# A change to a kernel

A Trainium2 kernel in raw Bass. Each change is traced through the code before it is run; then its result is given, and at the end why.

## The inputs

From the reference program:

~~~python
D_MODEL = 1024
BATCH = 1
SEQ = 2048
DEPTH = 1
D_MIX = D_MODEL
D_RET = D_MIX // 2
D_POOL = D_MIX - D_RET
RET_HEADS = 8
RET_HEAD_DIM = D_RET // RET_HEADS
RET_CHUNK = 128
ROPE_BASE = 10000.0
POOL_WINDOWS = (2, 4, 8, 16)
POOL_GROUPS = len(POOL_WINDOWS)
POOL_GROUP_DIM = D_POOL // POOL_GROUPS
D_IN_PROJ = 4 * D_RET + D_POOL
N_EXPERTS = 32
TOP_K = 4
D_EXPERT = D_MODEL
SWIGLU_LIMIT = 7.0
SWIGLU_ALPHA = 1.702
PLE_DIM = 256
NORM_EPS = 1e-5
GN_EPS = 1e-5
D_MIX_2 = D_MODEL
ATTN_WIDTH = D_MIX_2 // 2
SSM_WIDTH = D_MIX_2 - ATTN_WIDTH
QK_NOPE_DIM = 128
QK_ROPE_DIM = 64
V_HEAD_DIM = 128
N_ATTN_HEADS = ATTN_WIDTH // V_HEAD_DIM
Q_RANK = D_MODEL // 4
KV_RANK = D_MODEL // 8
ROPE_THETA = 10000.0
Q_BLOCK = 128
SSM_GROUP_CH = 16
SSM_GROUPS = SSM_WIDTH // SSM_GROUP_CH
SSM_STATE = 64
DT_MIN = 1e-3
DT_MAX = 1e-1
EPS = 1e-6
SPLITS = (Q_RANK, KV_RANK, QK_ROPE_DIM, ATTN_WIDTH, SSM_WIDTH, SSM_WIDTH)
D_IN = sum(SPLITS)
_drawn_inputs = setup_inputs
def setup_inputs(seed=0):
    out = dict(first_inputs(seed))
    for name, value in second_inputs(seed + 1).items():
        if name != "x":
            out[name + "_2"] = value
    return out
def setup_inputs(seed=0):
    import zlib
    import numpy as np
    out = dict(_drawn_inputs(seed))
    spreads = {}
    factors = {'expert_b_gate_up': 4.244,
     'expert_b_down': 3.424,
     'norm_ple_w': 37.163,
     's5_lam_re_2': 200.0,
     'b_glu_2': 8.0,
     's5_lam_im_2': 30.176,
     's5_log_dt_2': 31.552,
     's5_b_re_2': 41.736,
     's5_b_im_2': 42.016,
     's5_c_re_2': 41.368,
     's5_c_im_2': 41.968}
    for name, (base, spread) in spreads.items():
        noise = np.random.default_rng([zlib.crc32(name.encode()), seed]).standard_normal(out[name].shape)
        drawn = base * np.exp(spread * noise) if base else spread * noise
        out[name] = __import__('jax').numpy.asarray(drawn.astype(out[name].dtype))
    for name, factor in factors.items():
        out[name] = (out[name] * factor).astype(out[name].dtype)
    return out
~~~

## The kernel

This version passes the check below. Parts that the changes do not touch are left out, as marked.

~~~python
from contextlib import ExitStack
import math
import numpy as np
import concourse.bass as bass
from concourse import mybir
F32 = mybir.dt.float32
I32 = mybir.dt.int32
U32 = mybir.dt.uint32
ALU = mybir.AluOpType
ACT = mybir.ActivationFunctionType
AX = mybir.AxisListType.X
P = 128
SEQ, D = 2048, 1024
TILES = SEQ // P
KD = D // P
BANK = 512
# ... lines 17 to 20 left out
PROJ = 4 * D_RET + 512
# ... lines 22 to 30 left out
E, TOPK, CAP = 32, 4, SEQ
# ... lines 32 to 95 left out
def mixer_phase(nc, I, S):
    with ExitStack() as ctx:
# ... lines 98 to 100 left out
        with nc.sbuf_tensor("w_in_hi", [P, KD, PROJ], F32R) as w_hi:
            pass
        room = sb("w_in_room", [P, KD, PROJ])
        stage = on_stage(S["stage"], 0, 5 * 1024)
        slots = [stage[:, n * 1024:(n + 1) * 1024] for n in range(SLOTS_IN)]
        HW = PROJ // 2
        raw_in = [stage[:, n * HW:(n + 1) * HW] for n in range(4)]
# ... lines 108 to 125 left out
        before = sb("before", [P, P])
# ... lines 127 to 225 left out
        def _(sp):
            def load_x(t):
                sp.dma_start(x_sb[:, t % 3, :], x_t[t]).then_inc(s[f"x_in{t % 3}"], 16)
            def load_raw_in(h):
# ... lines 230 to 232 left out
                sp.dma_start(raw_in[h % 4], I["w_in"][0, k * P:(k + 1) * P, cols]).then_inc(s[f"raw_in{h % 4}"], 16)
# ... lines 234 to 350 left out
            for m, (c, k0, k1) in enumerate(UNITS[0:STAGES]):
                w = I["expert_w_gate_up"][0, bass.ds(e, 1), k0 * P:k1 * P, c * BANK:(c + 1) * BANK].squeeze(0)
                sp.dma_start(S["stage"][:, m, 0:k1 - k0, :], w.rearrange("(k p) n -> p k n", p=P)).then_inc(S["st_in"][m], 16)
# ... lines 354 to 359 left out
        def _(pool):
# ... lines 361 to 392 left out
            pool.wait_ge(s["scattered"], 16 * TOPK * TILES)
# ... lines 394 to 402 left out
        def _(act):
# ... lines 404 to 412 left out
            def copy_c(t, part):
# ... lines 414 to 416 left out
                else:
                    act.wait_ge(s["ret_ps"], t + 1)
                    for k in range(4):
                        last = act.activation(catT[:, k, :], SC[:, BANK + k * P:BANK + (k + 1) * P], ACT.Copy, scale=gain_out[:, k:k + 1])
                    last.then_inc(s["cat_ready"], 1)
            def evacuate(t, par, n, has_prev, bank=None):
# ... lines 423 to 431 left out
                act.activation(dst, (bank or PJ[n % 2])[:, 0:BANK], ACT.Copy, scale=rstd1[:, :]).then_inc(s["proj_sb"], 1)
# ... lines 433 to 457 left out
            def body(t, par, has_prev, has_next):
# ... lines 459 to 475 left out
                act.activation(tanh_g[:, :], vgu[:, par, BANK:2 * BANK], ACT.Tanh,
                               scale=0.5).then_inc(s["tanh_done"], 1)
# ... lines 478 to 508 left out
            def high_in(h):
                k, cols = h // 2, slice(h % 2 * HW, h % 2 * HW + HW)
                act.wait_ge(s[f"raw_in{h % 4}"], h // 4 * 16 + 16)
                act.activation(w_hi[:, k, cols], raw_in[h % 4], ACT.Copy, scale=gain_mix[:, k:k + 1]).then_inc(s["w_hi_ready"], 1)
# ... lines 513 to 518 left out
            act.activation(cos[:, :, :], ang[:, :, :], ACT.Sin, scale=0.5).then_inc(s["sines"], 1)
            for h in range(HEADS):
# ... lines 521 to 523 left out
                act.activation(decay[:, place_of(h), :], ahead[:, :], ACT.Exp, scale=LOG_GAMMA[h])
                act.activation(zeta[:, h:h + 1], back[:, :], ACT.Exp, scale=LOG_GAMMA[h])
                last = act.activation(xi[half, h // 2, :], step1[half, :], ACT.Exp, scale=LOG_GAMMA[h])
# ... lines 527 to 536 left out
        def _(dve):
# ... lines 538 to 572 left out
            def low_in(h):
# ... lines 574 to 578 left out
                dve.scalar_tensor_tensor(lo_in[k % 2][:, cols], raw_in[h % 4], gain_mix[:, k:k + 1], w_hi[:, k, cols],
# ... lines 580 to 595 left out
            def place(t, has_prev=True):
# ... lines 597 to 600 left out
                ch.link(dve.tensor_tensor(hit[:, :, :], onehot[:, :, :],
                                          slot[:, :].unsqueeze(1).to_broadcast([P, TOPK, E]), ALU.mult))
                ch.link(dve.tensor_reduce(posf[:, :], hit[:, :, :], AX, ALU.add))
                dve.tensor_copy(S["pos"][:, bass.ds(t * TOPK, TOPK)], posf[:, :])
                if has_prev:
                    dve.wait_ge(s["scattered"], t * (16 * TOPK))
# ... lines 607 to 609 left out
                dve.tensor_scalar(S["gates"][:, bass.ds(t * TOPK, TOPK)], ex[:, :], exrec[:, :], None,
# ... lines 611 to 699 left out
            def choose(t):
# ... lines 701 to 705 left out
                dve.tensor_copy(top4[:, :], top8[:, 0:TOPK])
                ch.link(dve.max_index(idx8[:, :], top8[:, :], lg[:, :]))
                ch.link(dve.tensor_copy(idxf[:, :], idx8[:, 0:TOPK]))
                ch.link(dve.tensor_tensor(onehot[:, :, :], iota_e[:, :].unsqueeze(1).to_broadcast([P, TOPK, E]),
                                          idxf[:, :].unsqueeze(2).to_broadcast([P, TOPK, E]), ALU.is_equal))
# ... lines 711 to 760 left out
        def _(pe):
# ... lines 762 to 771 left out
            def project(t, n, half, c):
# ... lines 773 to 777 left out
                for k in range(4):
                    pe.matmul(out, x_hi[:, k, :], w_hi[:, k, cols], start=(k == 0), stop=False)
                    pe.matmul(out, x_lo[:, k, :], w_hi[:, k, cols], start=False, stop=False)
# ... lines 781 to 790 left out
                for k in range(4, KD):
                    pe.matmul(out, x_hi[:, k, :], w_hi[:, k, cols], start=False, stop=False)
                    mm = pe.matmul(out, x_lo[:, k, :], w_hi[:, k, cols], start=False, stop=(k == KD - 1))
# ... lines 794 to 940 left out
            for k in range(KD):
# ... lines 942 to 944 left out
                for n, bank in enumerate(first_banks):
                    cols = slice(n * BANK, (n + 1) * BANK)
                    pe.matmul(bank[:, 0:BANK], x_hi[:, k, :], w_hi[:, k, cols], start=(k == 0), stop=False)
                    pe.matmul(bank[:, 0:BANK], x_lo[:, k, :], w_hi[:, k, cols], start=False, stop=False)
# ... lines 949 to 968 left out
Y_ROWS = 2 * SEQ * TOPK
MAX_TILES = 2 * E + (Y_ROWS - SEQ * TOPK) // HALF
LIMIT, ALPHA = 7.0, 1.702
GU_CHUNKS = 2 * FF // BANK
CHUNKS_W = GU_CHUNKS + D // BANK
# ... lines 974 to 989 left out
def gate_rows(w_lo):
    return w_lo[:, 0:GU_CHUNKS, :, :].rearrange("p c k n -> p (c k n)").bitcast(F32).rearrange("p (k n) -> p k n", n=D)
def expert_phase(nc, I, S):
    with ExitStack() as ctx:
# ... lines 994 to 996 left out
        w_hi = sb("w_hi", [P, CHUNKS_W, KD, BANK], F32R)
        w_lo = S["w_lo_gate"]
        stage, ids = S["stage"], S["ids"]
# ... lines 1000 to 1024 left out
        ctx.enter_context(nc.allow_non_contiguous_dma(reason="a tile's token numbers, a word per partition"))
# ... lines 1026 to 1053 left out
        def place(m):
            c, k0, k1 = UNITS[m]
            return c, slice(k0, k1), stage[:, m % STAGES, 0:k1 - k0, :]
# ... lines 1057 to 1059 left out
        def _(sp):
            def load(m, e):
                c, ks, staged = place(m)
                name, col = ("expert_w_gate_up", c) if c < GU_CHUNKS else ("expert_w_down", c - GU_CHUNKS)
                w = I[name][0, bass.ds(e, 1), ks.start * P:ks.stop * P, col * BANK:(col + 1) * BANK].squeeze(0)
                sp.dma_start(staged, w.rearrange("(k p) n -> p k n", p=P)).then_inc(st_in[m % STAGES], 16)
            e = read(sp, "order", 0, E - 1)
            for m in range(STAGES, N_UNITS):
                sp.wait_ge(s["lo_done"], m - STAGES + 1)
                load(m, e)
            with sp.Fori(1, E) as i:
                e = read(sp, "order", i, E - 1)
                for m in range(N_UNITS):
                    sp.wait_ge(s["lo_done"], i * N_UNITS + (m - STAGES + 1))
                    load(m, e)
# ... lines 1075 to 1078 left out
            for n in range(4):
                sp.dma_start(raw_half(S["stage"], n), half_of_map(I, n)).then_inc(S[f"proj_in{n}"], 16)
        @block.gpsimd
        def _(pool):
# ... lines 1083 to 1100 left out
            def first(i, g):
                gather(None if is_step(i, 0) else slot_of(i, 0), g, P)
# ... lines 1103 to 1109 left out
        def _(act):
# ... lines 1111 to 1119 left out
            def high(e, m):
                c, ks, staged = place(m)
                act.wait_ge(st_in[m % STAGES], (e * (N_UNITS // STAGES) + (m // STAGES + 1)) * 16)
                act.activation(w_hi[:, c, ks, :], staged, ACT.Copy).then_inc(s["hi_done"], 1)
            def tanh_of(g, c, n=P):
# ... lines 1125 to 1127 left out
                act.activation(act_of(c)[0:n], gate[0:n], ACT.Tanh, scale=ALPHA / 2).then_inc(s["tanh_ready"], 1)
# ... lines 1129 to 1133 left out
            def a_high(g, n, rows=P):
                ks = A_PARTS[n]
                act.wait_ge(s["aT_ps"], g * 3 + (n + 1))
                act.activation(a_hl[:, ks, 0, P - rows:P], turned(ks)[:, :, 0:rows], ACT.Copy, scale=0.5).then_inc(s["a_hi_ready"], 1)
# ... lines 1138 to 1233 left out
        def _(dve):
# ... lines 1235 to 1237 left out
            def low(e, m):
                c, ks, staged = place(m)
                dve.wait_ge(s["hi_done"], e * N_UNITS + (m + 1))
                dve.tensor_tensor(w_lo[:, c, ks, :], staged, w_hi[:, c, ks, :], ALU.subtract).then_inc(s["lo_done"], 1)
# ... lines 1242 to 1321 left out
            flat = stage[:, :, :, :].rearrange("p b k n -> p (b k n)")
            tc = Chain(dve, s["table_chain"])
            def numbers(iota, zero):
# ... lines 1325 to 1329 left out
            which = flat[:, 2 * E * E:2 * E * E + TILES * TOPK * E].rearrange("p (n e) -> p n e", e=E)
            e_of, row_f = (flat[:, 4096 + n * TILES * TOPK:4096 + (n + 1) * TILES * TOPK] for n in range(2))
            to_row, iota, zero, order, begin = (flat[:, 4096 + (4 + n) * E:4096 + (5 + n) * E] for n in range(5))
            shape = [P, TILES * TOPK, E]
            def row_starts():
                numbers(iota, zero)
# ... lines 1336 to 1403 left out
        def _(pe):
# ... lines 1405 to 1414 left out
            def product(out, hl, bf, c, ks, n):
                if n == P:
                    return split_product(pe, out, lambda k: hl[:, k, 0, :], lambda k: hl[:, k, 1, :], lambda k: bf[:, k, :],
                                         lambda k: w_hi[:, c, k, :], lambda k: w_lo[:, c, k, :], ks, 0, KD - 1)
                high_of(out, hl, c, ks, n)
                return short_of(out, bf, c, ks, n)
            def high_of(out, hl, c, ks, n):
                for k in ks:
                    both = hl[:, k, :, :].rearrange("p h c -> p (h c)")[:, n:n + P]
                    pe.matmul(out, both, w_hi[:, c, k, :], start=(k == 0), stop=False)
            def short_of(out, bf, c, ks, n):
                for k in ks:
                    rows = slice(k % 2 * n, k % 2 * n + n)
                    mm = pe.matmul(out[rows], bf[:, k, 0:n], w_lo[:, c, k, :], start=False, stop=(k >= KD - 2))
# ... lines 1429 to 1486 left out
Q_RANK, KV_RANK, ROPE_D, ATTN_W, SSM_W = 256, 128, 64, 512, 512
Z_COLS = Q_RANK + KV_RANK + ROPE_D + ATTN_W + 2 * SSM_W
Z_KV, Z_KR, Z_GA = Q_RANK, Q_RANK + KV_RANK, Q_RANK + KV_RANK + ROPE_D
# ... lines 1490 to 1505 stand in the diff
    ch.link(dve.tensor_scalar(total, total, 1.0 / count, eps, ALU.mult, ALU.add))
    rsqrt(dve, ch, y, total, t, done)
INV_RMS_LINKS = 12
def combine_phase(nc, I, S):
    with ExitStack() as ctx:
# ... lines 1511 to 1515 left out
        w_hi = sb("w_in2_hi", [P, KD, Z_COLS], F32R)
        w_lo = sb("w_in2_lo", [P, KD, Z_COLS], BF16)
        gain_ple = sb("gain_ple", [P, KD])
        gain_pre = sb("gain_pre", [P, KD])
        gain_final = sb("gain_final", [P, D])
        ident = sb("ident3", [P, P])
        slots = [sb(f"slots{u}", [P, TOPK], I32) for u in range(2)]
# ... lines 1523 to 1530 left out
        x2_hi = sb("x2_hi", [P, KD, P], F32R)
        x2_lo = sb("x2_lo", [P, KD, P], F32R)
# ... lines 1533 to 1540 stand in the diff
        scratch = on_stage(S["stage"], Z_COLS + 2 * DQ * GC, 3 * P)
        raw = scratch[0:DQ, :].rearrange("q (n p) -> q n p", n=3)
        logdt = sb("logdt5", [DQ, 2])
        b_raw = on_stage(S["stage"], Z_COLS, 2 * DQ * GC).rearrange("p (r q h) -> p r q h", r=2, q=DQ)
        lr2, li2, pw, b_bar, A1 = (S[n] for n in ("lr2", "li2", "pw", "b_bar", "A1"))
        work = S["beside"][:, TABLE_WORDS:]
        cut = lambda at, n: work[:, at * DQ:(at + n) * DQ].rearrange("p (n q) -> p n q", n=n)
        fac = cut(13, 2)
        lre, dt, mag, ang, turns, sin, cos, den, num, t5 = [scratch[:, n * DQ:(n + 1) * DQ] for n in range(10)]
        pw_t = [cut(15 + 8 * n, 8).rearrange("p (n r) q -> p n r q", r=2) for n in range(2)]
        b_t = [cut(31 + GC * n, GC).rearrange("p h q -> p (h q)").rearrange("p (q h) -> p q h", q=DQ) for n in range(2)]
        EIGHT = QS // 2
        tmp_a = [work[:, n * EIGHT * P:(n + 1) * EIGHT * P].rearrange("p (q s h) -> p q s h", q=EIGHT, s=T) for n in range(2)]
        TR = pb("TR3", 2 * BANK)
# ... lines 1555 to 1562 stand in the diff
        s = {n: sem("c_" + n) for n in names}
        ctx.enter_context(nc.allow_non_contiguous_dma(reason="gains, a word per partition"))
        ctx.callback(clear_semaphores, nc, dict(s))
        s.update({n: S["keep"].enter_context(nc.semaphore(n)) for n in ('y_in',)})
        s.update({f"proj_in{n}": S[f"proj_in{n}"] for n in range(4)})
# ... lines 1568 to 1571 left out
        def _(sp):
            def load(t, par):
                sp.dma_start(h[:, par, :], h_t[bass.ds(t, 1)].squeeze(0)).then_inc(s["h_loaded"], 16)
            def load_pp(t):
                sp.dma_start(pp_sb[:, :], pp_t[bass.ds(t, 1)].squeeze(0)).then_inc(s["pp_loaded"], 16)
            def store_x2(t, par, has_next, has_pp=True):
# ... lines 1578 to 1581 left out
                if has_next:
# ... lines 1583 to 1585 left out
                    load(t + 2, par)
            def store_z(t):
                sp.wait_ge(s["z_sb"], (t + 1) * len(Z_CHUNKS))
                sp.wait_ge(s["z_normed"], t + 1)
                if not is_step(t, 0):
                    sp.wait_ge(s["z_stored"], t * 16)
                sp.dma_start(z_t[bass.ds(t, 1)].squeeze(0), z_sb[:, :]).then_inc(s["z_stored"], 16)
# ... lines 1593 to 1605 stand in the diff
                sp.dma_start(raw[:, n, :], I[name][0].rearrange("d (q g) p -> (d q) (g p)", g=2)).then_inc(s["params"], 16)
            sp.dma_start(logdt[:, :], I["s5_log_dt_2"][0].rearrange("d (q g) -> (d q) g", g=2)).then_inc(s["params"], 16)
# ... lines 1608 to 1625 left out
        def _(pool):
            ch = Chain(pool, s["pool_chain"])
            make_identity(pool, ch, ident[:, :], s["ident_ready"])
            def gather(t, par, has_prev):
# ... lines 1630 to 1632 left out
                ch.link(pool.tensor_copy(slots[par][:, :], S["pos"][:, bass.ds(t * TOPK, TOPK)]))
                pool.sem_inc(s["y_seen"], 1)
                for k in range(TOPK):
                    pool.indirect_dma_start(y_rows[:, k, :], None, S["y"], bass.IndirectOffsetOnAxis(
                        ap=slots[par][:, k:k + 1], axis=0)).then_inc(s["y_in"], 16)
                pool.wait_ge(s["y_in"], t * (16 * TOPK) + 16 * TOPK)
# ... lines 1639 to 1647 left out
        def _(act):
            def squares_of(t):
                return x2_bf[:, :, :].rearrange("p k c -> p (k c)") if is_step(t, 0) else squares
# ... lines 1651 to 1667 left out
            def gate(t):
                act.wait_ge(s["g_ps"], t + 1)
                act.wait_ge(s["rstd_h_ready"], t + 1)
                act.activation(tanh[:, 0:BANK], G[:, 0:BANK], ACT.Tanh, scale=rstd_h[:, :])
                act.activation(tanh[:, BANK:], G[:, BANK:], ACT.Tanh, scale=rstd_h[:, :]).then_inc(s["tanh_done"], 1)
# ... lines 1673 to 1675 left out
            def square_2(t, par):
                act.wait_ge(s["x2_done"], t + 1)
                act.activation(squares_of(t), h[:, par, :], ACT.Square, accum_out=ss_2[:, :]).then_inc(s["sumsq_2"], 1)
            def copy_z(t, par, n):
                lo, hi = Z_CHUNKS[n]
                act.wait_ge(s["z_ps"], t * len(Z_CHUNKS) + (n + 1))
                if n == 0:
                    act.wait_ge(s["rstd_2_ready"], t + 1)
                    if not is_step(t, 0):
                        act.wait_ge(s["z_stored"], t * 16)
                act.activation(z_sb[:, lo:hi], Z[n % 2][:, 0:hi - lo], ACT.Copy,
                               scale=rstd_2[:, par:par + 1]).then_inc(s["z_sb"], 1)
            def square_z(t):
                act.wait_ge(s["z_sb"], t * len(Z_CHUNKS) + 1)
                if not is_step(t, 0):
                    act.wait_ge(s["z_normed"], t)
                act.activation(squares[:, 0:Z_KV], z_sb[:, 0:Z_KV], ACT.Square, accum_out=ss_z[:, 0:1])
                act.activation(squares[:, Z_KV:Z_KR], z_sb[:, Z_KV:Z_KR], ACT.Square, accum_out=ss_z[:, 1:2]).then_inc(s["sumsq_z"], 1)
# ... lines 1694 to 1704 stand in the diff
                if not is_step(t, 0):
                    copy_z(t - 1, 1 - par, 0)
                if has_this:
                    square_2(t, par)
                if not is_step(t, 0):
# ... lines 1710 to 1716 left out
                    if has_next:
                        copy_hT(t + 1)
                        if is_step(t, TILES - 3):
                            act.wait_ge(s["raw_ps"], 1)
                            act.activation(par_[:, :, :], RAW[:, 0:3 * DQ], ACT.Copy).then_inc(s["raw_sb"], 1)
                    copy_z(t - 1, 1 - par, 3)
                    if is_step(t, TILES - 3):
                        act.wait_ge(s["ang_ready"], 1)
                        act.activation(sin, ang, ACT.Sin)
                        act.activation(cos, ang, ACT.Sin, scale=0.5).then_inc(s["sines"], 1)
            act.wait_ge(s["gain_ple_in"], 16)
            for k in range(GATE_SPLIT):
# ... lines 1729 to 1731 left out
                act.activation(high_room[k] if k < 2 else w_gate_hi[:, row_of_high(k), :], w_gate[:, k, :], ACT.Copy,
                               scale=gain_ple[:, k:k + 1]).then_inc(s["gate_hi"], 1)
            act.wait_ge(s["gain_pre_in"], 16)
            high_weights((0, 1))
# ... lines 1736 to 1739 left out
            high_weights((2, 3))
            copy_hT(0)
            square_h(0, 0)
            high_weights(range(4, 9))
# ... lines 1744 to 1754 stand in the diff
                body(i * 2 + 1, 1, True, True)
                body(i * 2 + 2, 0, True, True)
# ... lines 1757 to 1761 left out
        def _(dve):
            ch = Chain(dve, s["dve_chain"])
            def low_x2(t):
                dve.wait_ge(s["x2T_ps"], t + 1)
                for n in range(2):
                    dve.wait_ge(s["x2_hi_ready"], t * 2 + (n + 1))
                    dve.tensor_tensor(x2_lo[:, 4 * n:4 * n + 4, :], TR[:, n * BANK:(n + 1) * BANK].rearrange("p (k c) -> p k c", k=4),
                                      x2_hi[:, 4 * n:4 * n + 4, :], ALU.subtract).then_inc(s["x2T_sb"], 1)
            def low_hT(t):
                dve.wait_ge(s["hT_ps"], t + 1)
                for n, (k0, k1) in enumerate(((0, 4), (4, GATE_SPLIT))):
                    dve.wait_ge(s["hT_hi_ready"], t * 2 + (n + 1))
                    dve.tensor_tensor(hT_lo[:, k0:k1, :], TR[:, k0 * P:k1 * P].rearrange("p (k c) -> p k c", k=k1 - k0),
                                      hT_hi[:, k0:k1, :], ALU.subtract).then_inc(s["hT_sb"], 1)
            def add_rows(t, par):
                dve.wait_ge(s["y_in"], t * (16 * TOPK) + 16 * TOPK)
                dve.wait_ge(s["h_loaded"], t * 16 + 16)
                for k in range(TOPK):
                    last = dve.scalar_tensor_tensor(h[:, par, :], y_rows[:, k, :], S["gates"][:, bass.ds(t * TOPK + k, 1)],
                                                    h[:, par, :], ALU.mult, ALU.add)
                    if k < TOPK - 1:
                        ch.link(last)
                ch.link(last)
# ... lines 1785 to 1806 stand in the diff
                if has_prev:
                    dve.wait_ge(s["z_sb"], (t - 1) * len(Z_CHUNKS))
                inv_rms(dve, ch, rstd_2[:, par:par + 1], ss_2[:, :], nt[:, :], D, EPS, s["rstd_2_ready"])
# ... lines 1810 to 1815 left out
                dve.tensor_scalar(z_sb[:, Z_KV:Z_KR], z_sb[:, Z_KV:Z_KR], rstd_z[:, 1:2], None,
                                  ALU.mult).then_inc(s["z_normed"], 1)
# ... lines 1818 to 1824 stand in the diff
                dve.wait_ge(S[f"gate_in{k}"], 16)
                dve.tensor_scalar(w_gate[:, k, :], w_gate[:, k, :], gain_ple[:, k:k + 1], None, ALU.mult).then_inc(s["gate_scaled"], 1)
            for k in range(GATE_SPLIT):
                dve.wait_ge(S[f"gate_in{k}"], 16)
                dve.wait_ge(s["gate_hi"], k + 1)
                dve.scalar_tensor_tensor(w_gate_lo[:, k, :], w_gate[:, k, :], gain_ple[:, k:k + 1],
# ... lines 1831 to 1850 stand in the diff
            dve.wait_ge(s["params"], 48)
            dve.tensor_copy(raw[:, 2, :].rearrange("q (g p) -> q g p", g=2),
                            logdt[:, :].unsqueeze(2).to_broadcast([DQ, 2, NS])).then_inc(s["raw_ready"], 1)
            with dve.Fori(1, TILES // 2 - 1) as i:
                ch.start(i * per + (base - per // 2))
# ... lines 1856 to 1861 stand in the diff
            tt = lambda out, a, b, op: dve.tensor_tensor(out, a, b, op)
            def steps():
                im = par_[:, 1, :]
                dve.wait_ge(s["raw_sb"], 1)
                dve.tensor_scalar(lre, par_[:, 0, :], -1e-4, None, ALU.min)
                ch.link(dve.tensor_copy(dt, par_[:, 2, :]))
# ... lines 1868 to 1877 left out
            def powers():
                im = par_[:, 1, :]
# ... lines 1880 to 1893 left out
                ch.link(tt(fac[:, :, :], fac[:, :, :], den.unsqueeze(1).to_broadcast([P, 2, DQ]), ALU.mult))
                for n in (1, 2, 4):
                    shape = [P, n, 2, DQ]
# ... lines 1897 to 1907 left out
            def inputs_map():
                dve.wait_ge(s["b_in"], 64)
                f = [fac[:, r, :].unsqueeze(2).to_broadcast([P, DQ, GC]) for r in range(2)]
# ... lines 1911 to 1914 left out
            def into_states(eighths):
                for n in eighths:
                    d, r = n // 4, n % 2
                    qs, shape = slice(n // 2 * EIGHT, (n // 2 + 1) * EIGHT), [P, EIGHT, T, GC]
# ... lines 1919 to 1923 left out
                    ch.link(tt(A1[:, qs, r, :].rearrange("p q (s h) -> p q s h", h=GC), tmp_a[0], tmp_a[1], ALU.add if r else ALU.subtract))
            ch.start(base + per // 2 + per * (TILES // 2 - 2))
# ... lines 1926 to 1931 stand in the diff
            inputs_map()
            dve.wait_ge(s["g_ps"], TILES)
            into_states(range(0, 1))
            low_x2(TILES - 2)
            finish(TILES - 1, 1, True, has_next=False)
            into_states(range(1, 3))
            norm_z(TILES - 2)
            low_x2(TILES - 1)
# ... lines 1940 to 1943 left out
        def _(pe):
# ... lines 1945 to 1950 left out
            def turn_raw():
                pe.wait_ge(s["raw_ready"], 1)
                for n in range(3):
                    mm = pe.transpose(RAW[:, n * DQ:(n + 1) * DQ], raw[:, n, :], ident[0:DQ, 0:DQ])
                mm.then_inc(s["raw_ps"], 1)
            def gate(t, halves=(0, 1)):
                pe.wait_ge(s["hT_sb"], t * 4 + 4)
                if is_step(t, 0):
# ... lines 1959 to 1974 left out
            def body(t, par, has_prev, has_this, has_next):
                if has_this and not is_step(t, 1):
# ... lines 1977 to 1979 left out
                    mm = pe.transpose(TR[:, k * P:(k + 1) * P], h[:, 1 - par, k * P:(k + 1) * P], ident[:, :])
                mm.then_inc(s["x2T_ps"], 1)
# ... lines 1982 to 1990 stand in the diff
                            turn_raw()
                    if has_prev or n > 1:
                        pe.wait_ge(s["z_sb"], (t - 1) * len(Z_CHUNKS) + (n - 1))
                    split_product(pe, Z[n % 2][:, 0:hi - lo], lambda k: x2_hi[:, k, :], lambda k: x2_lo[:, k, :],
                                  lambda k: x2_bf[:, k, :], lambda k: w_hi[:, k, lo:hi], lambda k: w_lo[:, k, lo:hi],
# ... lines 1996 to 2015 left out
GS, GC, NS = 32, 16, 64
QS = GS // 2
DQ = 2 * QS
# ... lines 2019 to 2024 left out
LAGS = (2 * T - 1) * GC
# ... lines 2026 to 2045 left out
TABLE_WORDS = 4 * DQ + SLOTS * 2 * DQ + 2 * DQ * GC
def state_tables(S):
    at, views = 0, []
    for words in (2 * DQ, 2 * DQ, SLOTS * 2 * DQ, 2 * DQ * GC):
# ... lines 2050 to 2052 left out
    return {"lr2": lr2.rearrange("p (r q) -> p r q", r=2), "li2": li2.rearrange("p (r q) -> p r q", r=2),
            "pw": pw.rearrange("p (n r q) -> p n r q", n=SLOTS, r=2), "b_bar": b_bar.rearrange("p (r q h) -> p r q h", r=2, q=DQ),
            "A1": S["shared"].rearrange("p (q r m) -> p q r m", q=DQ, r=2)}
# ... lines 2056 to 2063 left out
def states_phase(nc, I, S):
    with ExitStack() as ctx:
# ... lines 2066 to 2069 left out
        G = sb("G", [P, DQ, 2, SLOTS * GC])
# ... lines 2071 to 2076 left out
        g_size = part_g * SLOTS * GC
        used = DQ * 2 * SLOTS * GC - 2 * g_size
        C = g_flat[:, used:used + 2 * DQ * GC].rearrange("p (r q h) -> p r q h", r=2, q=DQ)
        C_last = sb("C_last", [P, 2, part_g, GC])
        u_words = U[0:GC, :, :].rearrange("p g c -> p (g c)")
# ... lines 2082 to 2084 left out
        skip = sb("skip", [GC, GS])
# ... lines 2086 to 2091 left out
        skip_m = per_state[0:GC, 0:GS * GC].rearrange("p (g m) -> p g m", g=GS)
# ... lines 2093 to 2111 left out
        def out_tables(dve, ch, d, part):
            qs = slice(d * QS + part * part_g, d * QS + (part + 1) * part_g)
            shape = [P, part_g, SLOTS, GC]
            order = slice(None, None, -1 if d else 1)
            p = [pw[:, order, r, qs].rearrange("p s q -> p q s").unsqueeze(3).to_broadcast(shape) for r in range(2)]
            values = C_last[:, :, :, :] if qs.stop == DQ else C[:, :, qs, :]
            c = [values[:, r].unsqueeze(2).to_broadcast(shape) for r in range(2)]
            out = [G[:, qs, r, :].rearrange("p q (s h) -> p q s h", h=GC) for r in range(2)]
# ... lines 2120 to 2126 left out
        def _(sp):
# ... lines 2128 to 2131 left out
            sp.dma_start(skip[:, :], I["s5_d_2"][0].rearrange("(g h) -> h g", h=GC)).then_inc(s["skip_in"], 16)
# ... lines 2133 to 2141 left out
            sp.wait_ge(s["s_act"], DQ)
# ... lines 2143 to 2161 left out
        def _(act):
# ... lines 2163 to 2169 left out
            act.activation(cos[:, :, :], cos[:, :, :], ACT.Sin, scale=0.5).then_inc(s["sines"], 1)
# ... lines 2171 to 2176 left out
            act.activation(u_perm[0], u_rows[:, 0, :, :].rearrange("p s (g h) -> p g s h", h=GC),
                           ACT.Copy).then_inc(s["u_by_group0"], 1)
            for n in range(4):
                act.wait_ge(s["c_ps"], n + 1)
                r, d = n // 2, n % 2
                src = PS[1 + n][:, :].rearrange("p (q g h) -> p q g h", g=2, h=GC)
# ... lines 2183 to 2188 left out
            for q in range(DQ):
# ... lines 2190 to 2193 left out
            for n in range(16):
                act.wait_ge(s["w_ps"], n + 1)
                d, first = n // 8, n % 8 // 2 * 8 + n % 2
                src, gs = PS[w_bank(n // 2, n % 2)][0:GC, :].rearrange("p (g m) -> p g m", g=4), slice(first, first + 7, 2)
                if d == 0:
                    act.activation(lags[:, gs, (T - 1) * GC:], src, ACT.Copy).then_inc(s["w_sb"], 1)
                else:
                    act.activation(lags[:, gs, 0:(T - 1) * GC], src[:, :, 0:(T - 1) * GC], ACT.Copy)
                    act.activation(lag0[:, gs, :], src[:, :, (T - 1) * GC:], ACT.Copy).then_inc(s["w_sb"], 1)
        @block.vector
        def _(dve):
# ... lines 2205 to 2222 left out
            dve.tensor_copy(u_perm[1], u_rows[:, 1, :, :].rearrange("p s (g h) -> p g s h", h=GC)).then_inc(s["u_by_group1"], 1)
# ... lines 2224 to 2227 left out
            ch.link(dve.tensor_copy(C_last[:, :, :, :], C[:, :, DQ - part_g:, :]))
# ... lines 2229 to 2233 left out
            ch.link(tt(skip_m, ident[0:GC, 0:GC].unsqueeze(1).to_broadcast([GC, GS, GC]),
                       skip[:, :].unsqueeze(2).to_broadcast([GC, GS, GC]), ALU.mult))
# ... lines 2236 to 2242 left out
            middle = lags[:, :, (T - 1) * GC:T * GC]
# ... lines 2244 to 2247 left out
        def _(pe):
# ... lines 2249 to 2276 left out
            for q in range(DQ):
# ... lines 2278 to 2284 left out
            pe.wait_ge(s["s_act"], DQ)
            for n in range(0, 16, 2):
# ... lines 2287 to 2290 left out
                for g in range(4):
                    q = d * QS + n % 8 // 2 * 4 + g
                    for r in range(2):
                        for g2 in range(2):
                            hp = slice(NS * g2, NS * g2 + NS)
                            mm = pe.matmul(PS[w_bank(n // 2, g2)][0:GC, g * P:(g + 1) * P], b_bar[hp, r, q, :],
                                           G[hp, q, r, d * GC:(d + T) * GC], start=(r == 0), stop=(r == 1))
                mm.then_inc(s["w_ps"], 2)
def attention_phase(nc, I, S):
    with ExitStack() as ctx:
# ... lines 2301 to 2304 left out
        at = 4 * DQ
# ... lines 2306 to 2343 left out
        scan = sb("scan", [P, 3, 2 * RUNS * DQ])
        kept, turned, carry = (scan[:, n, :].rearrange("p (d n r q) -> p d n r q", d=2, n=RUNS, r=2) for n in range(3))
        rest = S["shared"][:, FIRST_WORDS + 4 * BANK:FIRST_WORDS + 4 * BANK + 8 * DQ].rearrange("p (n r q) -> p n r q", n=4, r=2)
# ... lines 2347 to 2361 left out
        def _(sp):
            sp.wait_ge(S["lags_stored"], 16)
            for k in range(T):
                sp.dma_start(S["toep"][k * GC:(k + 1) * GC],
                             S["lags"][:, :, (T - 1 - k) * GC:(2 * T - 1 - k) * GC]).then_inc(s["toep_made"], 16)
# ... lines 2367 to 2376 left out
        def scan_states(pool, ch):
            tt = pool.tensor_tensor
            fwd, bwd = slice(0, QS), slice(QS, DQ)
# ... lines 2380 to 2446 left out
        def _(act):
# ... lines 2448 to 2471 left out
            def exps(u, par, h):
                act.wait_ge(s["max_done"], u + 1)
                act.activation(probs[:, h % 2, :], SC[:, :], ACT.Exp, scale=-1.0, bias=ntop[:, h % 2:h % 2 + 1],
# ... lines 2475 to 2699 left out
def outputs_phase(nc, I, S):
    with ExitStack() as ctx:
# ... lines 2702 to 2705 left out
        G = sb("G2", [P, DQ, 2, SLOTS * GC])
        toep = on_stage(S["stage"], 0, GS * P).rearrange("p (g c) -> p g c", g=GS)
        y_rows = S["y_rows"]
        ident = sb("ident52", [P, P])
        yT = [on_stage(S["stage"], GS * P + n * 2 * CHUNKS, 2 * CHUNKS).rearrange("p (g c) -> p g c", g=2) for n in range(2)]
# ... lines 2711 to 2718 left out
        def turned_back(eng, n, a):
            src = PS[4 + 2 * (n % 2) + a][:, 0:2 * P].rearrange("c (g s h) -> c g s h", g=2, s=T)
            dst = y_rows[:, a, :, 2 * GC * n:2 * GC * (n + 1)].rearrange("c s (g h) -> c g s h", g=2)
# ... lines 2722 to 2767 left out
        def _(pe):
# ... lines 2769 to 2779 left out
            for n in range(QS):
# ... lines 2781 to 2789 left out
                for d in range(2):
                    q = d * QS + n
                    for r in range(2):
                        for g2 in range(2):
                            hp = slice(NS * g2, NS * g2 + NS)
                            mm = pe.matmul(out[g2], G[hp, q, r, (1 - d) * GC:(1 - d + T) * GC], X[hp, d:d + CHUNKS, r, q],
# ... lines 2796 to 2810 left out
def output_phase(nc, I, S):
    with ExitStack() as ctx:
# ... lines 2813 to 2825 left out
        rounded, low, spare, home = (cutter(flat, at) for flat, at in (
            (S["out_r"][:, :], 0), (S["shared"], 0), (S["X"][:, :, :, :].rearrange("p c r q -> p (c r q)"), OUT_R_WORDS), (on_stage(S["stage"], 0, 5 * D), 0)))
# ... lines 2828 to 2868 left out
        def _(sp):
# ... lines 2870 to 2872 left out
            def load_g(t, par):
                sp.wait_ge(s["g_loaded"], t * 32)
                for n, cols in enumerate((slice(Z_GA, Z_U), slice(Z_GS, Z_COLS))):
# ... lines 2876 to 2878 left out
            def store(t, par):
                sp.wait_ge(s["out_ready"], t + 1)
                sp.sem_inc(s["out_seen"], 1)
                if not is_step(t, 0):
# ... lines 2883 to 2924 left out
        def _(act):
            def square_y(t, par):
                if not is_step(t, 0):
                    act.wait_ge(s["poly_ready"], t)
                act.activation(y_sq[:, :], y_of(t), ACT.Square).then_inc(s["y_sq_ready"], 1)
            def tanh_of_y(t):
                act.wait_ge(s["poly_ready"], t + 1)
                act.activation(tanh_y[:, :], poly[:, :], ACT.Tanh, scale=GELU_S * GELU_A).then_inc(s["tanh_y_ready"], 1)
            def ahead(t, par):
# ... lines 2934 to 2938 left out
                act.activation(tanh_g[:, :, :], g_in[:, par, :, :], ACT.Tanh, scale=0.5).then_inc(s["tanh_g_ready"], 1)
# ... lines 2940 to 2945 left out
            def high_weights(*ks):
                for k in ks:
                    act.wait_ge(s[f"out_in{k // 2}"], 32)
                    act.activation(out_hi[:, k, :], raw_out(k), ACT.Copy, scale=gain_out[:, k:k + 1]).then_inc(s["w_high"], 1)
            def body(t, par, has_prev, has_two, has_this, has_next):
                if has_this:
                    act.wait_ge(s["gT_ps"], t + 1)
                    act.activation(g_hi[:, :, :], TG[:, :], ACT.Copy, scale=0.5).then_inc(s["g_hi_ready"], 1)
                    act.wait_ge(s["g_hi_ready"], t + 1)
                    act.activation(g_bf[:, :, :], g_hi[:, :, :], ACT.Copy).then_inc(s["gT_sb"], 1)
                if has_prev:
                    act.wait_ge(s["cT_ps"], t)
                    for n, part in enumerate(HALVINGS):
                        act.activation(c_hi[:, 4 * n:4 * n + 4, :], TC[:, n * BANK:(n + 1) * BANK], ACT.Copy,
                                       scale=part).then_inc(s["c_hi_ready"], 1)
# ... lines 2961 to 2966 left out
                if is_step(t, 0):
                    high_weights(0, 1, 2, 3)
                if has_this:
                    act.wait_ge(s["pre_ready"], t + 1)
                    act.activation(tanh_p, pre, ACT.Tanh, scale=0.5).then_inc(s["tanh_p_ready"], 1)
                if has_next:
                    tanh_of_y(t + 1)
                if is_step(t, 0):
                    ahead(0, 0)
                    high_weights(4, 5)
# ... lines 2977 to 2981 left out
                if is_step(t, 0):
                    high_weights(6, 7)
# ... lines 2984 to 3002 left out
        def _(dve):
# ... lines 3004 to 3008 left out
            def gelu_out(t, par):
                if not is_step(t, 0):
# ... lines 3011 to 3062 left out
            def low_weights(*ks):
                for k in ks:
                    dve.wait_ge(s["w_high"], k + 3)
                    dve.scalar_tensor_tensor(out_lo[:, k, :], raw_out(k), gain_out[:, k:k + 1], out_hi[:, k, :],
                                             ALU.mult, ALU.subtract).then_inc(s["w_low"], 1)
# ... lines 3068 to 3154 left out
def two_blocks(nc, I, out):
    with ExitStack() as ctx:
        sb = lambda name, shape, dt: ctx.enter_context(nc.sbuf_tensor(name, shape, dt))
        dram = lambda name, shape, dt=F32: nc.dram_tensor(name, shape, dt, kind="Internal").ap()
        S = {
            "keep": ctx,
            "pos": sb("pos", [P, TILES * TOPK], I32),
            "gates": sb("gates", [P, TILES * TOPK], F32),
            "order": sb("order", [P, E], I32),
            "starts": sb("starts", [P, E + 1], I32),
# ... lines 3165 to 3167 left out
            "stage": sb("stage", [P, STAGES, KP, BANK], F32),
# ... lines 3169 to 3192 left out
        with ExitStack() as joined:
            with nc.sbuf_tensor("w_gate_hi", [P, GATE_SPLIT, D], F32R) as S["w_gate_hi"]:
                pass
            S["w_lo_gate"] = joined.enter_context(nc.sbuf_tensor("w_lo_gate", [P, CHUNKS_W, KD, BANK], BF16))
            S.update({f"gate_in{k}": ctx.enter_context(nc.semaphore(f"gate_in{k}")) for k in range(KD)})
            S.update({f"proj_in{n}": ctx.enter_context(nc.semaphore(f"proj_in{n}")) for n in range(4)})
# ... lines 3199 to 3204 left out
            with nc.sbuf_tensor("out_r", [P, OUT_R_WORDS], F32R) as S["out_r"]:
# ... lines 3206 to 3233 left out
~~~

## The check

Each version is built for the chip and then run in the instruction-level simulator with its race detector on. The run must end, and the outputs must be finite and agree with the reference within bounds. A version can fail by a data race, a semaphore race, a deadlock, NaN or inf, wrong values, a read of memory that it has not written, or a refusal by the build. The simulator fills memory that was never written with NaN and refuses most reads of bytes that still belong to an earlier tile.

## Change 1, to the kernel above

~~~diff
--- before.py
+++ after.py
@@ -1490,16 +1490,18 @@
 Z_U, Z_GS = Z_GA + ATTN_W, Z_GA + ATTN_W + SSM_W
 Z_CHUNKS = [(c, min(c + BANK, Z_COLS)) for c in range(0, Z_COLS, BANK)]
 EPS = 1e-6
-HALF_Z = Z_COLS // 2
+HALVES_Z = ((0, 2 * BANK), (2 * BANK, Z_COLS))
 GATE_SPLIT = 5
 def row_of_high(k):
     return (k - 2) % GATE_SPLIT
 def on_stage(stage, first, count):
     return stage[:, :, :, :].rearrange("p b k n -> p (b k n)")[:, first:first + count]
 def raw_half(stage, n):
-    return on_stage(stage, n % 4 * HALF_Z, HALF_Z)
+    lo, hi = HALVES_Z[n // KD]
+    return on_stage(stage, n % 4 * 2 * BANK, hi - lo)
 def half_of_map(I, n):
-    return I["w_in_2"][0, n // 2 * P:(n // 2 + 1) * P, n % 2 * HALF_Z:n % 2 * HALF_Z + HALF_Z]
+    lo, hi = HALVES_Z[n // KD]
+    return I["w_in_2"][0, n % KD * P:(n % KD + 1) * P, lo:hi]
 def is_step(t, n):
     return isinstance(t, int) and t == n
 def inv_rms(dve, ch, y, total, t, count, eps, done=None):
@@ -1533,8 +1535,8 @@
         x2_bf = sb("x2_bf", [P, KD, P], BF16)
         high_room = [w[:, :, :].rearrange("p k c -> p (k c)") for w in (x2_hi, x2_lo)]
         z_sb = on_stage(S["stage"], 0, Z_COLS)
-        tanh = on_stage(S["stage"], 2 * Z_COLS, D)
-        par_ = on_stage(S["stage"], 2 * Z_COLS + D, 3 * DQ).rearrange("p (n q) -> p n q", n=3)
+        tanh = on_stage(S["stage"], 8 * BANK, D)
+        par_ = on_stage(S["stage"], Z_COLS + 2 * DQ * GC + 3 * P, 3 * DQ).rearrange("p (n q) -> p n q", n=3)
         ss_h, ss_3, ss_2, rstd_h, rstd_3, nt = (sb(n, [P, 1]) for n in ("ss_h", "ss_3", "ss_2", "rstd_h", "rstd_3", "nt"))
         rstd_2 = sb("rstd_2", [P, 2])
         ss_z, rstd_z, nt_z = (sb(n, [P, 2]) for n in ("ss_z", "rstd_z", "nt_z"))
@@ -1555,8 +1557,8 @@
         G = pb("G3", 2 * BANK)
         RAW = pb("RAW3", BANK)
         Z = [pb("Z0", BANK), pb("Z1", BANK)]
-        raw_in = [raw_half(S["stage"], n) for n in range(4)]
-        half_of = lambda w, n: w[:, n // 2, n % 2 * HALF_Z:n % 2 * HALF_Z + HALF_Z]
+        raw_in = lambda n: raw_half(S["stage"], n)
+        half_of = lambda w, n: w[:, n % KD, HALVES_Z[n // KD][0]:HALVES_Z[n // KD][1]]
         names = """gain_ple_in gain_pre_in gain_final_in ident_ready gate_scaled gate_hi gate_lo pp_loaded hT_hi_ready proj_hi proj_lo y_seen y_used h_loaded h2_done hT_ps hT_sb
             sumsq_h rstd_h_ready g_ps tanh_done h3_done sumsq_3 x2_done sumsq_2 rstd_2_ready x2T_ps x2_hi_ready x2T_sb
             z_ps z_sb x2_stored z_stored dve_chain pool_chain params b_in raw_ready raw_ps raw_sb ang_ready sines sumsq_z z_normed""".split()
@@ -1593,13 +1595,18 @@
             sp.dma_start(gain_ple[:, :], I["norm_ple_w"][0].rearrange("(k p) -> p k", p=P)).then_inc(s["gain_ple_in"], 16)
             sp.dma_start(gain_pre[:, :], I["pre_norm_g_2"][0].rearrange("(k p) -> p k", p=P)).then_inc(s["gain_pre_in"], 16)
             load(0, 0)
+            sp.wait_ge(s["y_in"], 16 * TOPK)
+            def load_raw(numbers):
+                for n in numbers:
+                    sp.wait_ge(s["proj_lo"], n - 3)
+                    sp.dma_start(raw_in(n), half_of_map(I, n)).then_inc(s[f"proj_in{n % 4}"], 16)
+            load_raw((4,))
+            sp.wait_ge(s["h_loaded"], 16)
+            load(1, 1)
+            load_raw((5, 6))
             load_pp(0)
             sp.dma_start(gain_final[:, :], I["final_norm_w"].partition_broadcast(P)).then_inc(s["gain_final_in"], 16)
-            sp.wait_ge(s["h_loaded"], 16)
-            load(1, 1)
-            for n in range(4, 2 * KD):
-                sp.wait_ge(s["proj_lo"], n - 3)
-                sp.dma_start(raw_in[n % 4], half_of_map(I, n)).then_inc(s[f"proj_in{n % 4}"], 16)
+            load_raw(range(7, 2 * KD))
             store_x2(0, 0, True)
             sp.wait_ge(s["proj_lo"], 2 * KD)
             for n, name in enumerate(("s5_lam_re_2", "s5_lam_im_2")):
@@ -1694,11 +1701,13 @@
             def high_weights(halves):
                 for n in halves:
                     act.wait_ge(s[f"proj_in{n % 4}"], 16 * (n // 4 + 1))
-                    act.activation(half_of(w_hi, n), raw_in[n % 4], ACT.Copy,
-                                   scale=gain_pre[:, n // 2:n // 2 + 1]).then_inc(s["proj_hi"], 1)
+                    act.activation(half_of(w_hi, n), raw_in(n), ACT.Copy,
+                                   scale=gain_pre[:, n % KD:n % KD + 1]).then_inc(s["proj_hi"], 1)
             def body(t, par, has_this, has_next):
                 if not is_step(t, 0):
                     copy_x2T(t - 1)
+                if is_step(t, 1):
+                    high_weights((13, 14, 15))
                 if has_this:
                     gate(t)
                     square_3(t, par)
@@ -1744,11 +1753,11 @@
             gate(0)
             square_h(1, 1)
             copy_hT(1)
-            high_weights((9, 10))
+            high_weights((9,))
             square_3(0, 0)
+            high_weights((10,))
+            square_2(0, 0)
             high_weights((11, 12))
-            square_2(0, 0)
-            high_weights(range(13, 16))
             body(1, 1, True, True)
             body(2, 0, True, True)
             with act.Fori(1, TILES // 2 - 2) as i:
@@ -1785,22 +1794,23 @@
                 dve.sem_inc(s["y_used"], 1)
                 dve.sem_inc(s["h2_done"], 1)
             def scale_of(t):
-                low_hT(t)
                 dve.wait_ge(s["sumsq_h"], t + 1)
                 inv_rms(dve, ch, rstd_h[:, :], ss_h[:, :], nt[:, :], D, NORM_EPS)
                 dve.tensor_scalar(rstd_h[:, :], rstd_h[:, :], 0.5, None, ALU.mult).then_inc(s["rstd_h_ready"], 1)
-            def finish(t, par, has_prev, meanwhile=((), ()), has_next=True):
+            def finish(t, par, has_prev, meanwhile=(None, None), has_next=True):
                 dve.wait_ge(s["tanh_done"], t + 1)
                 dve.wait_ge(s["pp_loaded"], t * 16 + 16)
                 ch.link(dve.scalar_tensor_tensor(tanh[:, :], tanh[:, :], 1.0, pp_sb[:, :], ALU.add, ALU.mult))
                 dve.scalar_tensor_tensor(h[:, par, :], tanh[:, :], 0.5, h[:, par, :],
                                          ALU.mult, ALU.add).then_inc(s["h3_done"], 1)
-                low_weights(meanwhile[0])
+                if meanwhile[0]:
+                    meanwhile[0]()
                 dve.wait_ge(s["sumsq_3"], t + 1)
                 inv_rms(dve, ch, rstd_3[:, :], ss_3[:, :], nt[:, :], D, NORM_EPS)
                 dve.scalar_tensor_tensor(h[:, par, :], h[:, par, :], rstd_3[:, :], gain_final[:, :],
                                          ALU.mult, ALU.mult).then_inc(s["x2_done"], 1)
-                low_weights(meanwhile[1])
+                if meanwhile[1]:
+                    meanwhile[1]()
                 if has_next:
                     add_rows(t + 1, 1 - par)
                 dve.wait_ge(s["sumsq_2"], t + 1)
@@ -1818,7 +1828,7 @@
             def low_weights(halves):
                 for n in halves:
                     dve.wait_ge(s["proj_hi"], n + 1)
-                    dve.scalar_tensor_tensor(half_of(w_lo, n), raw_in[n % 4], gain_pre[:, n // 2:n // 2 + 1], half_of(w_hi, n),
+                    dve.scalar_tensor_tensor(half_of(w_lo, n), raw_in(n), gain_pre[:, n % KD:n % KD + 1], half_of(w_hi, n),
                                              ALU.mult, ALU.subtract).then_inc(s["proj_lo"], 1)
             dve.wait_ge(s["gain_ple_in"], 16)
             for k in range(GATE_SPLIT, KD):
@@ -1831,20 +1841,23 @@
                                          high_room[k] if k < 2 else w_gate_hi[:, row_of_high(k), :],
                                          ALU.mult, ALU.subtract).then_inc(s["gate_lo"], 1)
             dve.wait_ge(s["gain_pre_in"], 16)
-            low_weights(range(4))
+            low_weights((0, 1))
             add_rows(0, 0)
+            low_weights((2, 3))
+            low_hT(0)
             low_weights((4,))
             scale_of(0)
             low_weights((5, 6, 7))
             add_rows(1, 1)
-            low_weights((8, 9))
             dve.wait_ge(s["gain_final_in"], 16)
-            finish(0, 0, False, ((10,), (11,)), False)
+            finish(0, 0, False, (lambda: (low_hT(1), low_weights((8, 9))), lambda: low_weights((10,))), False)
             scale_of(1)
-            low_weights(range(12, 16))
+            low_weights((11, 12))
+            low_x2(0)
+            low_weights((13, 14, 15))
             base = ch.n
-            low_x2(0)
             finish(1, 1, False)
+            low_hT(2)
             scale_of(2)
             norm_z(0)
             per = (ch.n - base) * 2
@@ -1856,6 +1869,7 @@
                 for u in range(2):
                     low_x2(i * 2 + (u - 1))
                     finish(i * 2 + u, u, True)
+                    low_hT(i * 2 + (u + 1))
                     scale_of(i * 2 + (u + 1))
                     norm_z(i * 2 + (u - 1))
                 assert ch.n == per, ch.n
@@ -1926,6 +1940,7 @@
             steps()
             low_x2(TILES - 3)
             finish(TILES - 2, 0, True)
+            low_hT(TILES - 1)
             scale_of(TILES - 1)
             norm_z(TILES - 3)
             powers()
@@ -1982,9 +1997,9 @@
                 if has_this and not is_step(t, 1):
                     gate(t, (1,))
                 pe.wait_ge(s["x2T_sb"], t * 3)
-                if is_step(t, 1):
-                    pe.wait_ge(s["proj_lo"], 2 * KD)
                 for n, (lo, hi) in enumerate(Z_CHUNKS):
+                    if is_step(t, 1) and n % 2 == 0:
+                        pe.wait_ge(s["proj_lo"], (n // 2 + 1) * KD)
                     if n == len(Z_CHUNKS) - 1 and has_next:
                         turn(t + 1, 1 - par)
                         if is_step(t, TILES - 3):
~~~

### Trace

1. Hunks in diff order.
 - Constants: `HALVES_Z` = ((0,1024),(1024,1984)) replaces two halves of 992. Slots are `n % 4 * 1024`, and k becomes `n % KD`.
 - `tanh` moves from stage words 3968..4992 to 4096..5120. `par_` moves from 4992..5088 to 3392..3488.
 - `raw_in` becomes a function, and `half_of` follows the new halves.
 - SP: a wait on `y_in` >= 64, then raw 4, `load(1,1)`, raws 5 and 6, `pp` and `gain_final`, raws 7..15.
 - ACT: gain index `n % KD`; highs 13..15 move into `body(1)` after `copy_x2T(0)`; highs 9..12 are interleaved with `square_3(0)` and `square_2(0)`.
 - DVE: `low_hT` leaves `scale_of`; `finish` takes callables; the lows are regrouped; `low_x2(0)` moves ahead of lows 13..15.
 - PE: for t = 1, `proj_lo` >= 8 before chunk 0 and >= 16 before chunk 2.

2. Is each half the right data? n=0: k=0, columns 0..1024. n=7: k=7, same columns. n=8: k=0, columns 1024..1984, 960 wide. n=15: k=7. `raw_half`, `half_of_map`, `half_of` and the gain column all use the same `n // KD` and `n % KD`, so widths and gains match. Over n = 0..15 every column of every k is written once into `w_hi` and `w_lo`.

3. Stage map. The raw slots cover 0..4096, 1024 words each; the 960-wide ones end earlier. `tanh` at 4096..5120 is disjoint from them, which matters because `gate(0)` writes `tanh` while raws 9..11 can still be arriving. The mixer takes `on_stage(S["stage"], 0, 5 * 1024)`, so word 5120 is within the tensor. `z_sb` is 0..1984, `b_raw` 1984..3008, `scratch` 3008..3392 and `par_` 3392..3488: the last four are disjoint from each other and from `tanh`. `par_` lies in slot 3, but its first write is at step TILES-3, long after low 15. The parameter DMAs into `scratch` follow `sp.wait_ge(s["proj_lo"], 2 * KD)`.

4. The first four raws are loaded in the expert phase, now into 0..4096 instead of 0..3968. The waits before that loop are left out. The printed table there, `which`, occupies 2048..4096, so the old slot 3 (2976..3968) already overlapped it and the added 128 words belong to the same view; the next tables start at exactly 4096. No new neighbour is touched in the printed lines.

5. Slot reuse. Load n waits `proj_lo` >= n-3, so low n-4 is complete. DVE runs its lows as 0,1 / 2,3 / 4 / 5,6,7 / 8,9 / 10 / 11,12 / 13,14,15, still ascending, so the count names the right half. Each low first waits `proj_hi` >= n+1, and ACT's highs ascend too, so both readers of a slot precede its refill. For n=12 the high waits `proj_in0` >= 64, its fourth load; each earlier load on that semaphore was consumed before the next was issued.

6. Does the new SP wait stall anything? `y_in` reaches 64 from `gather(0)` on Pool, and the printed part of that needs nothing from SP. Pool itself waits 64 before a further gather, so only the first four gathers can bring the count to 64. Later increments only raise it, which leaves a >= wait satisfied. The addition introduces no ambiguous count.

7. Deadlock walk, start.
 - DVE does lows 0,1, then `add_rows(0)` (`y_in` 64, `h_loaded` 16), then lows 2,3. `low_hT(0)` needs `copy_hT(0)`, which on ACT follows only highs 0..3, all preloaded.
 - Low 4 needs load 4 (`proj_lo` 1). `scale_of(0)` needs `square_h(0,0)`, which on ACT precedes high 4.
 - Lows 5..7 need loads waiting on counts 2, 3 and 4. `add_rows(1)` needs `load(1,1)`, issued right after raw 4.
 - High 8 on ACT needs load 8 (count 5), reached by low 4. `gate(0)` and `square_h(1,1)` then proceed.

8. Deadlock walk, `finish(0)`. It waits `tanh_done` 1, increments `h3_done`, then calls `low_hT(1)`. That needs `hT_hi_ready` 4 from `copy_hT(1)`, which ACT issues before `square_3(0)`. Lows 8,9 need high 9, also before `square_3(0)`. Then `sumsq_3` comes from `square_3(0)`. Low 10 needs high 10, which precedes `square_2(0)`. Then `sumsq_2` arrives. Lows 11,12 need loads waiting on counts 8 and 9. No circle appears.

9. Deadlock walk, step 1. `low_x2(0)` needs `copy_x2T(0)`, on ACT after high 12 but before high 13. Highs 13..15 need counts 10, 11, 12, all reached before `low_x2(0)`. Then lows 13..15 run, and `finish(1)` needs `gate(1)`'s tanh, which on ACT follows high 15. PE chunk 2 waits `proj_lo` 16 and `z_sb` 1; neither depends on chunk 2. `turn(2)` precedes `low_hT(2)`, still right after `finish(1)`. This closes.

10. May chunks 0 and 1 start with only eight lows? Chunks 0 and 1 are columns 0..1024, exactly halves 0..7; chunks 2 and 3 use halves 8..15 and wait for 16. Every needed column is written first.

11. The riskier consequence: can `copy_z(0,0,0)` write `z_sb[0:512]`, inside raw slot 0, while low 12 still reads it? Previously PE's wait for 16 covered that. Now `z_ps` 1 follows PE's `x2T_sb` >= 3, which includes both `low_x2(0)` increments, and `low_x2(0)` stands after low 12 on DVE. The Trainium skill's PSUM page states that VectorE's queue is strict FIFO. High 12 is covered by the same chain, since low 12 waits for `proj_hi` >= 13. Chunk 1 writes 512..1024, also slot 0. Chunk 2 writes 1024..1536, slot 1, but its `z_ps` follows `proj_lo` 16. Each write is ordered behind its raw readers.

12. Does the earlier `low_hT(1)` overwrite `hT_lo` under `gate(0)`? `finish(0)` first waits `tanh_done` 1, which follows `g_ps` 1, so gate 0's matmuls have ended. TR reuse by the transposes of x2 could in the old order already start before `low_hT(1)`, since `x2_done` preceded it; the earlier read only narrows that window.

13. Chain counts. `low_x2`, `low_hT` and `low_weights` show no `ch.link`, so moving `base` past `low_x2(0)` leaves `per` unchanged, and the assert still matches. In the loop and in the tail `low_hT` stands directly before `scale_of`, as the old body did. The lambdas run after `low_weights` is defined. No operand changes engine or memory.

14. `squares` is defined in lines left out. Its uses in `body(1)` follow high 15 on ACT, and `square_h(1,1)` keeps its place beside raws in flight; nothing printed puts it on the moved words.

15. Weighing: no fault found. The riskiest access is the early `z_sb` write into slot 0, closed by `pe.wait_ge(s["x2T_sb"], t * 3)` with `low_x2(0)` placed after `low_weights((11, 12))`. What remains open is the unseen waits in the expert phase. The forecast is a pass.

Verdict before the run: it passes the check (chance of passing: 83 in 100).

### Result

The version passed the check. It also gave the right result on a Trainium2 chip.

## Why change 1 passed

A near version failed with a semaphore race:

~~~text
SemaphoreRace: SP (I-14402) increments semaphore 199:c_h_loaded from 16 to 32 and is not ordered after DVE (I-15099)'s wait for it >= 16, which can be met by SP (I-14398) (incremented it to 16) and also by this update: on hardware the wait may pass after either.
~~~

From that version to this one:

~~~diff
--- before.py
+++ after.py
@@ -1602,4 +1602,5 @@
                     sp.dma_start(raw_in(n), half_of_map(I, n)).then_inc(s[f"proj_in{n % 4}"], 16)
             load_raw((4,))
+            sp.wait_ge(s["h_loaded"], 16)
             load(1, 1)
             load_raw((5, 6))
~~~

The easiest break is the moved `load(1, 1)`. `load(0, 0)` and `load(1, 1)` both add 16 to `h_loaded`, and `add_rows(0, 0)` on DVE waits for 16 before it reads the first `h` tile. Nothing in front of the second load orders it after that DVE wait. `sp.wait_ge(s["y_in"], 16 * TOPK)` concerns the gathers. `load_raw((4,))` waits only for `proj_lo` >= 1, which `low_weights((0, 1))` can reach before DVE gets to `add_rows(0, 0)`.

`sp.wait_ge(s["h_loaded"], 16)`, directly before `load(1, 1)`, keeps it right: SP issues the second load only once the first has given its full 16, so 16 can mean only that the first tile landed. The near version differs by that line alone. Its message has SP's increment "from 16 to 32" unordered after DVE's wait for >= 16, which either update can meet. The ids likely are `load(1, 1)` for I-14402, `load(0, 0)` for I-14398 and the wait in `add_rows(0, 0)` for I-15099.

The deciding rule is in the message, and the Trainium skill's DMA page agrees: of two DMAs in flight on one semaphore, the later one's early engine completions can fill the count before the earlier has landed. The kernel before the change had the same wait before `load(1, 1)`.

The trace in hindsight. The forecast was right, but no step examined the `h_loaded` count that the near version breaks; step 15 names step 11's `z_sb` write as riskiest instead.

Step 1's list of SP's work, "then raw 4, `load(1,1)`", leaves out `sp.wait_ge(s["h_loaded"], 16)`, and step 7's "issued right after raw 4" is false: that wait stands between the two. Step 7's "follows only highs 0..3" is also false: the `gate_hi` activations and the waits on `gain_ple_in` and `gain_pre_in` come before `copy_hT(0)` too.

Step 12's remark that in the old order the transposes of x2 could start in `TR` before `low_hT(1)` does not fit the old kernel's pass: `low_hT(1)` reads `TR`, so that would have been a data race, and some line left out must order the two.

Step 6 tests `y_in` alone. Steps 4, 12 and 14 rest partly on left-out lines; the pass settles those doubts for the simulator, and the chip run separately gave the right result.

To carry over. When a DMA that shares a completion semaphore with an earlier one is moved forward, check that its issue is still ordered after the earlier full count, by a wait of its engine or through another engine, or after every consumer's wait on that count.
